# A change to a kernel

A Trainium2 kernel in raw Bass. Each change is traced through the code before it is run; then its result is given, and at the end why.

## The inputs

From the reference program:

~~~python
D_MODEL = 1024
BATCH = 1
SEQ = 512
DEPTH = 2
N_MIXERS = 2
N_GDN_LAYERS = (DEPTH + N_MIXERS - 1) // N_MIXERS
N_MLA_LAYERS = DEPTH // N_MIXERS
GDN_HEADS = 8
GDN_HEAD_DIM = 128
GDN_KEY_DIM = GDN_HEADS * GDN_HEAD_DIM
GDN_VALUE_DIM = GDN_HEADS * GDN_HEAD_DIM
GDN_CONV = 4
GDN_CHUNK = 64
GDN_IN = 2 * GDN_KEY_DIM + 2 * GDN_VALUE_DIM + 2 * GDN_HEADS
MLA_HEADS = 8
MLA_NOPE = 128
MLA_ROPE = 64
MLA_V = 128
MLA_Q_RANK = 384
MLA_KV_RANK = 256
MLA_IN = MLA_Q_RANK + MLA_KV_RANK + MLA_ROPE
ROPE_THETA = 10000.0
Q_BLOCK = 128
D_FF = ((8 * D_MODEL + 3 * 256 - 1) // (3 * 256)) * 256
N_MOD = 6
EPS = 1e-6
CHUNK = 64
MEM_LEN = 256
NEG_INF = -1e30
A_Q_HEADS = 8
A_KV_HEADS = 2
A_HEAD_DIM = 64
A_WINDOW = 128
A_WIN_CHUNKS = A_WINDOW // CHUNK
A_WIDTH = A_Q_HEADS * A_HEAD_DIM
B_HEADS = 4
B_KEY_DIM = 128
B_VAL_DIM = 128
B_WIDTH = B_HEADS * B_VAL_DIM
ROT_BASE = 10000.0
C_WIDTH = D_MODEL
C_CONV = 3
X_HEADS = 4
X_HEAD_DIM = D_MODEL // X_HEADS
ODD_IN = 4 * C_WIDTH
def setup_inputs(seed=0):
    out = dict(first_inputs(seed))
    for name, value in second_inputs(seed + 1).items():
        if name != "x":
            out[name + "_2"] = value
    return out
def setup_inputs(seed=0):
    import zlib
    import numpy as np
    out = dict(_drawn_inputs(seed))
    spreads = {}
    factors = {'gdn_norm_g': 3.212,
     'mla_q_norm_g': 8.0,
     'mla_kv_norm_g': 6.393,
     'e_norm_2': 5.453,
     'e_sink_2': 64.0,
     'o_norm_2': 17.451,
     'o_conv_b_2': 64.0,
     'c_norm_2': 8.0,
     'c_mem_norm_2': 8.0,
     'final_norm_2': 29.912}
    for name, (base, spread) in spreads.items():
        noise = np.random.default_rng([zlib.crc32(name.encode()), seed]).standard_normal(out[name].shape)
        drawn = base * np.exp(spread * noise) if base else spread * noise
        out[name] = __import__('jax').numpy.asarray(drawn.astype(out[name].dtype))
    for name, factor in factors.items():
        out[name] = (out[name] * factor).astype(out[name].dtype)
    return out
~~~

## The kernel

This version passes the check below. Parts that the changes do not touch are left out, as marked.

~~~python
from contextlib import ExitStack, contextmanager
import numpy as np
import concourse.bass as bass
from concourse import mybir
ALU = mybir.AluOpType
ACT = mybir.ActivationFunctionType
AX_X = mybir.AxisListType.X
F32 = mybir.dt.float32
F32R = mybir.dt.float32r
I32 = mybir.dt.int32
P = 128
T = 512
TT = T // P
# ... lines 14 to 21 left out
SILU = "silu_and_others"
LN_EXP = "natural_log_exp_and_others"
CHUNK = 64
HALF = 64
TABLES = ["ident", "ones", "upto", "decay_neg", "strict", "causal_neg", "band_neg0", "band_neg1"]
HALF_TABLES = ["ident64"] + [f"level{n}" for n in range(6)]
def tables():
    i = np.arange(P)
    row, col = i[:, None], i[None, :]
    t = {
        "ident": row == col,
        "ones": np.ones((P, P)),
        "upto": row <= col,
        "decay_neg": np.where(row <= col, 0.0, NEG),
        "strict": row < col,
        "causal_neg": np.where(col <= row, 0.0, NEG),
        "band_neg0": np.where((row >= CHUNK) & (col < CHUNK), NEG, 0.0),
        "band_neg1": np.where((row < CHUNK) & (col >= CHUNK), NEG, 0.0),
    }
    row, col = i[:, None] % HALF, i[None, 0:HALF]
    t["ident64"] = row == col
    for n in range(6):
        s = 1 << n
        below = (row // s == col // s + 1) & (col // s % 2 == 0)
        t[f"level{n}"] = (col // s == row // s + 1) & (row // s % 2 == 0) if n == 0 else below
# ... lines 47 to 59 left out
    inv_rope = (f(10000.0) ** (-np.arange(0, 64, 2, dtype=f) / f(64))).astype(f)
    cols = np.stack([np.tile(inv_rope, 4),
                     np.tile(np.repeat(np.array([1.0, -1.0], f), 32), 2)], 1).astype(f)
    return square, wide, cols
VEC_A = [("ada_b0", 48), ("ada_b1", 48), ("conv_w0", 8), ("conv_w1", 8), ("conv_w2", 8), ("conv_b", 8)]
# ... lines 65 to 71 stand in the diff
PLAN += [("e_kv", 2), ("e_a", 8), ("e_b", 16), ("e_out", 8)]
PLAN += [("x0", 24), ("x0_out", 8), ("o", 32), ("o_out", 8), ("x1", 24), ("x1_out", 8)]
SLAB0, USE0 = {}, {}
_s = _u = 0
# ... lines 76 to 82 stand in the diff
SS0 = [0] + [KD + 2 * r for r in range(9)]
UNIT0 = {"mla": 0, "e": 32, "x0": 64, "x1": 80}
PROB, PT = (8, 9), (10, 11)
VEC_ROWS = P + sum(n for _, n in VEC_B)
TWO_PI = 2 * np.pi
ADA_ROWS = 2
# ... lines 89 to 94 stand in the diff
class Own:
    def __init__(self, eng, sem):
        self.eng, self.sem, self.base, self.off, self.n = eng, sem, 0, 0, 0
    def __call__(self, ins):
        ins.then_inc(self.sem, 1)
        self.n += 1
        return self.n
    def settle(self, n=None):
        self.eng.wait_ge(self.sem, self.off + self.base + (self.n if n is None else n))
# ... lines 104 to 106 left out
    def each(self, i, per, count, start=0):
# ... lines 108 to 112 left out
        self.base, self.off, self.n = outer + per * count, 0, 0
def build(nc, a, out):
    ctx = ExitStack()
    with ctx:
        def sb(name, shape, dt=F32):
            return ctx.enter_context(nc.sbuf_tensor(name, shape, dt))
        def sem(name):
            return ctx.enter_context(nc.semaphore(name))
        xT = sb("xT", [P, KD, T])
        hH, hL = sb("hH", [P, KD, T], F32R), sb("hL", [P, KD, T], F32R)
        stage = [sb(f"stage{n}", [P, SLAB]) for n in range(2)]
        wH = [sb(f"wH{n}", [P, SLAB], F32R) for n in range(WSLOTS)]
        wL = [sb(f"wL{n}", [P, SLAB], F32R) for n in range(WSLOTS)]
        RA = sb("RA", [P, 24, T], F32R)
        yH, yL = RA[:, 0:8], RA[:, 8:16]
        uH, uL = RA[:, 0:8], RA[:, 8:16]
# ... lines 129 to 137 stand in the diff
        vraw, osq, ors, head_out = yt[:], A[:, 11], A[:, 10], A[:, 11]
        tab_cols = len(TABLES) * P + len(HALF_TABLES) * HALF
        tab = sb("tab", [P, tab_cols + 2 + 24 * 4])
        cols2, cw = tab[:, tab_cols:tab_cols + 2], tab[:, tab_cols + 2:].rearrange("p (n c) -> p n c", c=4)
        def table(name):
            if name in HALF_TABLES:
                at = len(TABLES) * P + HALF_TABLES.index(name) * HALF
                return tab[:, at:at + HALF]
# ... lines 146 to 149 left out
        at, col = 0, {}
        for group, base in ((VEC_A, 0), (VEC_B, P)):
            at = base
            for name, n in group:
                col[name] = vec[:, at:at + n]
                at += n
            assert at <= base + P
# ... lines 157 to 160 left out
        bc8 = sb("bc8", [P, 3, 8])
        tok = sb("tok", [P, 5, TT, 8])
        tmp8 = sb("tmp8", [P, 4, TT, 8])
        inv = sb("inv", [P, 2, TT * HALF])
        Xs, XTs, Ps = inv[:, 0], inv[:, 1], A[:, 12, 0:TT * HALF]
        S = sb("S", [P, 2, P])
# ... lines 167 to 169 left out
        banks = [ctx.enter_context(nc.psum_tensor(f"bank{n}", [P, T], F32)) for n in range(8)]
        acc, SS, B3, B4, B5, B6, B7 = banks[:2], banks[2], *banks[3:]
        rstd, tn = B6, (B4, B5)
        late, late2 = A[:, 17], A[:, 16]
        w_loaded = [sem(f"w_loaded{n}") for n in range(2)]
        w_high = sem("w_high")
# ... lines 176 to 182 stand in the diff
        turned, turned_out = sem("turned"), sem("turned_out")
        act_own, dve_own, pool_own = sem("act_own"), sem("dve_own"), sem("pool_own")
        x_ready, sq_ready, ss_done = sem("x_ready"), sem("sq_ready"), sem("ss_done")
        sq_summed = sem("sq_summed")
        fsq_ready, fsq_summed, fss_done, fvar_ready = (sem(n) for n in ("fsq_ready", "fsq_summed", "fss_done", "fvar_ready"))
        late_ready, pre_silu, post_silu = sem("late_ready"), sem("pre_silu"), sem("post_silu")
        rstd_ready, t_ready, hh_ready, h_ready = sem("rstd_ready"), sem("t_ready"), sem("hh_ready"), sem("h_ready")
        yt_ready, yh_ready, y_ready = sem("yt_ready"), sem("yh_ready"), sem("y_ready")
        mod_ready = sem("mod_ready")
        sc_ready, nm_ready, exp_done, pn_ready = sem("sc_ready"), sem("nm_ready"), sem("exp_done"), sem("pn_ready")
        tr_ready, pt_ready, pv_done = sem("tr_ready"), sem("pt_ready"), sem("pv_done")
        sil_ready, u_ready, vec_ready, f_norm = sem("sil_ready"), sem("u_ready"), sem("vec_ready"), sem("f_norm")
        r_vt, r_qk, r_vtok, r_sc, r_scm, r_pv, r_osq, r_oss, r_ors = (
            sem(f"r_{n}") for n in ("vt", "qk", "vtok", "sc", "scm", "pv", "osq", "oss", "ors"))
        x_memt, x_memp, x_memhi, x_vp, x_vtok, x_pv = (sem(f"x_{n}") for n in ("memt", "memp", "memhi", "vp", "vtok", "pv"))
        out_done, scaled_out = sem("out_done"), [sem(f"scaled_out{t}") for t in range(TT)]
        otok = A[:, 8:16].rearrange("p (t a) c -> p t (a c)", t=TT)
        g = {n: sem("g_" + n) for n in (
            "abT", "ab", "gates", "gsum", "conv", "silu", "sq", "ss", "rn", "rows", "kb", "qn", "dec", "erow", "gram", "ktr",
            "vtr", "xt", "x", "xq", "p_ps", "p", "xp", "tok", "v", "wt_ps", "wt", "v_ps", "vn", "s_ps", "s", "o_ps", "osq", "oss",
            "ors", "gs", "qd", "edec", "zab", "azb", "sp", "eb", "gexp")}
        m = {n: sem("m_" + n) for n in (
# ... lines 205 to 213 left out
            return w.rearrange("(k p) (n c) -> n p k c", p=P, c=cols)
        @block.sync
        def _(sp):
            def load(s, src, kc, cols=P):
                if s >= 2:
# ... lines 219 to 228 stand in the diff
                    load(SLAB0[name] + i, v[i], kc)
            def ffn_loads(f):
                gate, up = by_cols(a["ffn_w_gate"][f]), by_cols(a["ffn_w_up"][f])
                for part, (k0, n) in enumerate(PARTS):
                    s0 = SLAB0[f"f{f}{part}up"]
# ... lines 234 to 241 left out
            sp.dma_start(cbc[:], a["c"].broadcast_to((P, D))).then_inc(c_in, 16)
            sp.dma_start(A[:, 16, 0:P], a["vectors"][0:P, :]).then_inc(vec_in, 16)
            sp.dma_start(A[0:VEC_ROWS - P, 17, 0:P], a["vectors"][P:VEC_ROWS, :]).then_inc(vec_in, 16)
            sp.dma_start(tab[:], a["square"]).then_inc(small_in, 16)
            load_ada(0)
# ... lines 247 to 253 stand in the diff
                for j in range(4):
                    load(SLAB0["gdn"] + i * 4 + j, vin[i + 8 * j], KD)
            def head_ada(i):
                for n in range(ADA_HEAD + (3 * i + 1) // 2, ADA_HEAD + (3 * i + 4) // 2):
# ... lines 258 to 265 stand in the diff
                head_slabs(i + 1)
                head_ada(i)
            head_ada(7)
            residual_loads("gdn_out", a["gdn_w_out"][0], KD)
            ffn_loads(0)
# ... lines 271 to 276 left out
            for i in range(4):
                load(SLAB0["mla"] + i * 3, vq[i], 3, 256)
                load(SLAB0["mla"] + i * 3 + 1, vr[i], 3)
                load(SLAB0["mla"] + i * 3 + 2, vkv[i], 2, 512)
# ... lines 281 to 314 left out
            rows = out[0].rearrange("(t p) d -> t p d", p=P)
            for t in range(TT):
                sp.wait_ge(scaled_out[t], 1)
                sp.dma_start(rows[t], otok[:, t]).then_inc(out_done, 16)
            sp.wait_ge(out_done, 16 * TT)
        @block.gpsimd
        def _(pool):
            def split(s, n):
                raw, high, low = stage[s % 2], wH[s % WSLOTS], wL[s % WSLOTS]
                pool.wait_ge(w_loaded[s % 2], (s // 2 + 1) * 16)
                if s >= WSLOTS:
                    pool.wait_ge(slab_done, s - WSLOTS + 1)
# ... lines 327 to 336 stand in the diff
                    elif name[0] == "f" and name.endswith("down"):
                        split(SLAB0[name] + i, PARTS[int(name[2])][1] * P)
                    else:
                        split(SLAB0[name] + i, SLAB)
        @block.tensor
        def _(pe):
# ... lines 343 to 346 left out
            def halves(s, kc=KD, cols=P):
                return slab_view(wH[s % WSLOTS], kc, cols), slab_view(wL[s % WSLOTS], kc, cols)
            def product(bank, s, xh, xl, kc=KD, n=T, cols=P, at=0, first=True, last=True):
                h, l = halves(s, kc, cols)
                for k in range(kc):
                    c = slice(at, at + P)
# ... lines 353 to 356 left out
            def slab(s, slot, uses, xh, xl, kc=KD, n=T):
                pe.wait_ge(w_split, s + 1)
                free(slot, uses)
                product(acc[slot], s, xh, xl, kc, n).then_inc(slab_done, 1)
            def pair_chunks(s, uses, chunks):
                for c in chunks:
                    j, k = divmod(c, KD)
                    if k == 0:
                        pe.wait_ge(w_split, s + j + 1)
# ... lines 366 to 370 left out
                    if k == KD - 1:
                        mm.then_inc(slab_done, 1)
            def first_pair(which, s, uses, sums=None):
                pe.wait_ge(w_split, s + 2)
                free(0, uses)
                free(1, uses)
                for k in range(KD):
# ... lines 378 to 380 left out
                    for j in range(2):
# ... lines 382 to 385 left out
                        if k == KD - 1:
                            mm.then_inc(slab_done, 1)
# ... lines 388 to 395 left out
            def final_squares():
# ... lines 397 to 399 left out
                pe.matmul(B7[:], ones, tb[:, 0, :], start=False, stop=True).then_inc(fss_done, 1)
# ... lines 401 to 405 left out
            def out_turn(k):
# ... lines 407 to 409 left out
                turn_over((B4, B5)[k % 2], [A[:, k, t * P:(t + 1) * P] for t in range(TT)]).then_inc(turned, 1)
# ... lines 411 to 417 left out
            def residual(name, xh, xl, kc, ready, count, r=None, behind=None):
                s0, u0 = SLAB0[name], USE0[name]
                def turn(i, first=False):
                    for j in range(2):
                        if first and j == 0:
                            pe.wait_ge(w_split, s0 + 1)
                            free(0, u0 // 2)
                            for k in range(kc):
                                pe.wait_ge(ready, count - kc + k + 1)
# ... lines 427 to 430 left out
                            mm.then_inc(slab_done, 1)
# ... lines 432 to 453 left out
            pe.transpose(B3[:, 0:P], A[:, 16, 0:P], ident)
            rows = VEC_ROWS - P
            pe.transpose(B3[:, P:VEC_ROWS], A[0:rows, 17, 0:P], ident[0:rows, 0:rows]).then_inc(turned, 1)
            pe.wait_ge(x_in, 16)
            xtok = A[:, 0:8].rearrange("p (t a) c -> p t (a c)", t=TT)
            for k in range(KD):
                if k >= 2:
# ... lines 461 to 477 stand in the diff
                    pe.matmul(acc[j][:], h, hL[:, k, :], start=False, stop=False)
                    mm = pe.matmul(acc[j][:], l, hH[:, k, :], start=False, stop=k == KD - 1)
                    if k == KD - 1:
                        mm.then_inc(slab_done, 1)
            def gates_of_tokens():
                pe.wait_ge(g["abT"], 1)
                for t in range(TT):
                    mm = pe.transpose(B3[:, 16 * t:16 * t + 16], A[0:16, 12, t * P:(t + 1) * P], ident[0:16, 0:16])
                mm.then_inc(g["ab"], 1)
            def gate_sums():
                pe.wait_ge(g["gates"], 1)
                gflat = tok[:, 4].rearrange("p t h -> p (t h)")
                pe.matmul(B4[:, 0:32], table("upto"), gflat, start=True, stop=True)
                pe.matmul(B4[:, 32:64], ones, gflat, start=True, stop=True).then_inc(g["gsum"], 1)
            q, k_, v, gs0, E, dec, gs1, LT, kdec, XT, ktok, wT, Pm, vn = (A[:, n] for n in range(14))
            gs, attn = (gs0, gs1), dec
            def head_sums(i, chunks):
                for pair in range(2):
                    pair_chunks(SLAB0["gdn"] + i * 4 + 2 * pair, USE0["gdn"] // 2 + i * 2 + pair,
                                [c - 2 * KD * pair for c in chunks if c // (2 * KD) == pair])
            def head_squares(i):
                for j, bank in enumerate((B3, B7)):
                    pe.wait_ge(g["sq"], i * 2 + j + 1)
                    pe.matmul(bank[:], ones, sq[:, j, :], start=True, stop=True).then_inc(g["ss"], 1)
            def head_rows(i):
                if i:
                    pe.wait_ge(g["s"], i * 3)
                for t in range(TT):
                    pe.matmul(SS[:, t * P:(t + 1) * P], tok[:, 4, t, i:i + 1].broadcast_to((P, P)), table("upto"), start=True, stop=True)
                for t in range(TT):
                    mm = pe.matmul(B5[:, t * P:(t + 1) * P], tok[:, 1, t, i:i + 1].broadcast_to((P, P)), ident, start=True, stop=True)
                mm.then_inc(g["rows"], 1)
            def head(i, ahead):
# ... lines 511 to 540 left out
                for n in range(1, 6):
                    pe.wait_ge(g["x"], i * 6 + n)
                    blocks(B3, LT, own_block, Xs, half_block).then_inc(g["p_ps"], 1)
# ... lines 544 to 550 left out
                    blocks(B4, XTs, half_block, Ps, half_block, (0, 1) if n < 5 else (0,)).then_inc(g["xq"], 1)
# ... lines 552 to 563 left out
                pe.wait_ge(g["tok"], i + 1)
# ... lines 565 to 592 left out
                pe.matmul(B4[:], ones, osq, start=True, stop=True).then_inc(g["oss"], 1)
# ... lines 594 to 616 left out
            def attend(base, units, score, widths, pv, fill=None):
                for u in range(units + 2):
                    if u < units:
                        pe.wait_ge(exp_done, base + u + 1)
                        score(u, (B3, B4)[u % 2]).then_inc(sc_ready, 1)
# ... lines 622 to 634 left out
            def latent_q(i, n):
                if n == 0:
                    pe.wait_ge(w_split, SLAB0["mla"] + i * 3 + 1)
                free(n, USE0["mla"] // 2 + i * 3)
                product(acc[n], SLAB0["mla"] + i * 3, cqH, cqL, 3, cols=256, at=P * n).then_inc(slab_done if n else m["part"], 1)
            def latent_pair(i, ahead):
                u0, s0 = USE0["mla"] // 2 + i * 3, SLAB0["mla"] + i * 3
                pe.wait_ge(w_split, s0 + 2)
                pe.wait_ge(y_ready, i * 2 + 8)
                product(SS, s0 + 1, cqH, cqL, 3).then_inc(slab_done, 1)
                pe.wait_ge(w_split, s0 + 3)
                for n in range(2):
                    free(n, u0 + 1)
                    product(acc[n], s0 + 2, ckH, ckL, 2, cols=512, at=P * n).then_inc(m["part"], 1)
                for n in range(2):
# ... lines 650 to 658 left out
                    mm.then_inc(slab_done if n else m["part"], 1)
# ... lines 660 to 815 left out
        def _(act):
# ... lines 817 to 819 left out
            def inv_sqrt(ready, count, out, in_, mean, times=1.0, load=True):
                if load:
                    act.preload_act_table_set(LN_EXP)
                act.wait_ge(ready, count)
# ... lines 824 to 842 left out
            def residual(name, r, gain=None, final=None, out=False):
                u0 = USE0[name] // 2
                act.wait_ge(ss_done, SS0[r])
                for k in range(KD):
# ... lines 847 to 854 left out
                    if final is not None:
                        if k >= 2:
                            act.wait_ge(fsq_summed, k - 1)
                        act.activation(tb[:, 0 if k else 1, :], xT[:, k, :], ACT.Square, scale=final[:, k:k + 1]).then_inc(fsq_ready, 1)
# ... lines 859 to 870 left out
            def copy_sum(b, s, out, func=ACT.Copy, n=T, wait=slab_done):
# ... lines 872 to 885 left out
            for k in range(KD):
                act.wait_ge(turned, k + 2)
                act.activation(xT[:, k, :], (B4, B5)[k % 2][:], ACT.Copy).then_inc(x_ready, 1)
# ... lines 889 to 893 left out
            def head_sum(i, j):
                row, b = (q, k_, vraw)[j], j % 2
                act.wait_ge(slab_done, SLAB0["gdn"] + i * 4 + j + 1)
                act.activation(pads[:, j, 3:3 + T], acc[b][:], ACT.Copy)
                if i:
                    act.wait_ge(*((g["qd"], i), (g["ktr"], i), (g["vtr"], i))[j])
                act.activation(row, acc[b][:], ACT.Copy, scale=cw[:, j * 8 + i, 3:4]).then_inc(taken[b], 1)
            def head_silu(i, j):
                row = (q, k_, vraw)[j]
                act.wait_ge(g["conv"], i * 3 + j + 1)
                act.activation(row, row, ACT.Silu).then_inc(g["silu"], 1)
            def head_square(i, j):
                act.wait_ge(g["silu"], i * 3 + 2 - j)
                act.activation(sq[:, j, :], (k_, q)[j], ACT.Square).then_inc(g["sq"], 1)
            def head_rnorms(i):
                for j, (bank, times) in enumerate(((B3, 1.0), (B7, P ** -0.5))):
# ... lines 910 to 917 stand in the diff
            def head_end(i):
                inv_sqrt(g["oss"], i + 1, ors, B4[:], 1.0 / P, load=False).then_inc(g["ors"], 1)
                act.wait_ge(yt_ready, i + 1)
                high_y(i, i, head_out)
            def head(i, ahead):
                if ahead:
                    head_sum(i + 1, 0)
                    head_sum(i + 1, 1)
                act.preload_act_table_set(SILU)
                act.wait_ge(taken[1], USE0["gdn"] // 2 + i * 2 + 3)
                act.activation(gs[i % 2], gs[i % 2], ACT.Silu).then_inc(g["gs"], 1)
                if ahead:
                    head_silu(i + 1, 0)
                act.wait_ge(g["wt_ps"], i + 1)
                act.activation(wT, B3[:], ACT.Copy, scale=-1.0).then_inc(g["wt"], 1)
                for t in range(TT):
                    c = slice(t * P, (t + 1) * P)
                    act.wait_ge(g["v_ps"], i * 4 + t + 1)
                    act.activation(vn[:, c], B4[:, c], ACT.Copy).then_inc(g["vn"], 1)
                    if ahead:
                        if t == 0:
                            head_sum(i + 1, 2)
                            head_silu(i + 1, 1)
                        elif t == 1:
                            head_square(i + 1, 0)
                        elif t == 2:
                            head_square(i + 1, 1)
                if ahead:
                    head_silu(i + 1, 2)
                act.preload_act_table_set(LN_EXP)
# ... lines 948 to 954 stand in the diff
                head_sum(0, j)
            act.preload_act_table_set(LN_EXP)
            ab = B3[:, 0:64].rearrange("p (t h) -> p t h", h=16)
            act.wait_ge(g["azb"], 1)
            act.activation(tmp8[:, 0], ab[:, :, 8:16], ACT.Exp, scale=-1.0).then_inc(g["eb"], 1)
            act.wait_ge(par_in, 16)
            own(act.activation(bc8[:, 0, :], bc8[:, 0, :], ACT.Exp))
            act.wait_ge(g["azb"], 1)
# ... lines 963 to 982 stand in the diff
            residual("gdn_out", 1)
            norm("ffn0", modT[:, 24:32])
            ffn(0, 2)
            act.wait_ge(mod_ready, 2)
            norm("mix1", modT[:, 48:56])
            act.dma_start(A[:, 11].bitcast(I32), a["positions"].broadcast_to((P, T))).then_inc(wide_in, 16)
            act.dma_start(WIDE[:, 2:8], a["wide"].rearrange("p (a c) -> p a c", c=T)).then_inc(wide_in, 16)
            for j in range(5):
                if j == 3:
                    act.wait_ge(m["ang"], 2)
                    act.activation(WIDE[:, 1], A[:, 0], ACT.Sin).then_inc(m["sin"], 1)
                    act.activation(WIDE[:, 0], A[:, 1], ACT.Sin, scale=-1.0, bias=float(np.pi / 2)).then_inc(m["sin"], 1)
# ... lines 995 to 997 left out
            inv_sqrt(m["ss"], 3, tb[:, 0, :], B3[:], 1.0 / 384).then_inc(m["rs"], 1)
            inv_sqrt(m["ss"], 5, tb[:, 1, :], B4[:], 1.0 / 256, load=False).then_inc(m["rs"], 1)
            act.wait_ge(slab_done, SLAB0["mla_in"] + 6)
# ... lines 1001 to 1003 left out
            def attend(base, units, scale, widths, sink=None, pt=None, load=False):
                for u in range(units + 1):
                    if u < units:
                        n = widths[u] * P
                        if u == 0 and load:
                            act.preload_act_table_set(LN_EXP)
                        act.wait_ge(nm_ready, base + u + 1)
                        act.wait_ge(tr_ready, base + u + 1)
                        ins = act.activation(A[:, PROB[u % 2], 0:n], (B3, B4)[u % 2][:, 0:n], ACT.Exp, scale=scale,
# ... lines 1013 to 1027 left out
            for i in range(0, 4):
                for n in range(2):
                    copy_sum(n, SLAB0["mla"] + i * 3 if n else i * 4, qn[:, n], wait=slab_done if n else m["part"])
# ... lines 1031 to 1084 left out
            for i in range(0, 4):
# ... lines 1086 to 1092 left out
                inv_sqrt(r_oss, i + 1, tb[:, 1, :], B6[:], 1.0 / P).then_inc(r_ors, 1)
# ... lines 1094 to 1119 left out
            for i in range(0, 8):
                if i == 0:
                    act.preload_act_table_set(SILU)
# ... lines 1123 to 1128 left out
            act.preload_act_table_set(LN_EXP)
# ... lines 1130 to 1135 left out
        def _(dve):
# ... lines 1137 to 1139 left out
            def per_tile(col4):
                return col4.unsqueeze(2).broadcast_to((P, TT, P))
            def tiles(t):
                return t.rearrange("p (t c) -> p t c", c=P)
            def on_tiles(t, width=P):
# ... lines 1145 to 1153 stand in the diff
                    ins.then_inc(ada_summed, 1)
            def gain_of(n, gain, at):
                dve.wait_ge(ada_summed, (at + 8) // ADA_ROWS)
                own(dve.scalar_tensor_tensor(out=gainA[:, n], in0=modT[:, at:at + 8], scalar=1.0, in1=gain,
                                             op0=ALU.add, op1=ALU.mult))
            def norm(which, gain, shift):
# ... lines 1160 to 1165 left out
                def low(k, j):
                    dve.wait_ge(hh_ready, 8 * n + k + 1)
                    dve.scalar_tensor_tensor(out=hL[:, k, :], in0=tn[j][:], scalar=shift[:, k:k + 1],
                                             in1=hH[:, k, :].bitcast(F32), op0=ALU.add, op1=ALU.subtract).then_inc(h_ready, 1)
# ... lines 1170 to 1179 left out
            def residual(name, gate, r=None, gain=None, norm=None, final=False):
                s0, u0 = SLAB0[name], USE0[name]
                for k in range(KD):
                    dve.wait_ge(slab_done, s0 + k + 1)
                    dve.scalar_tensor_tensor(out=xT[:, k, :], in0=acc[k % 2][:], scalar=gate[:, k:k + 1], in1=xT[:, k, :],
                                             op0=ALU.mult, op1=ALU.add).then_inc(taken[k % 2], 1)
                    if gain is not None:
                        dve.wait_ge(hh_ready, KD * NORM_OF[norm] + k + 1)
                        dve.scalar_tensor_tensor(out=hL[:, k, :], in0=xT[:, k, :], scalar=gain[:, k:k + 1],
                                                 in1=hH[:, k, :].bitcast(F32), op0=ALU.mult, op1=ALU.subtract).then_inc(h_ready, 1)
                    if r is not None and 1 <= k < KD - 1:
# ... lines 1191 to 1193 left out
                        dve.tensor_tensor(sq[:, 1, :], sq[:, 1, :], sq[:, 0, :], ALU.add).then_inc(sq_summed, 1)
                    if final and 1 <= k < KD - 1:
# ... lines 1196 to 1198 left out
                        dve.tensor_tensor(tb[:, 1, :], tb[:, 1, :], tb[:, 0, :], ALU.add).then_inc(fsq_summed, 1)
            def scaled(b, s, out, by=late):
                dve.wait_ge(slab_done, s + 1)
                return dve.tensor_tensor(out, acc[b][:], by, ALU.mult)
            def low_y(n, chunk, src=None):
                dve.wait_ge(yh_ready, n + 1)
                dve.tensor_tensor(yL[:, chunk, :], yt[:] if src is None else src, yH[:, chunk, :].bitcast(F32),
                                  ALU.subtract).then_inc(y_ready, 1)
                dve.wait_ge(y_ready, n + 1)
            def ffn(f):
                for part, (k0, n) in enumerate(PARTS):
                    s0, u0 = SLAB0[f"f{f}{part}up"], USE0[f"f{f}{part}up"] // 2
                    for i in range(n):
# ... lines 1212 to 1216 left out
                        dve.wait_ge(slab_done, s0 + i * 2 + 2)
                        dve.tensor_tensor(A[:, 1], acc[1][:], A[:, 0], ALU.mult).then_inc(taken[1], 1)
                        dve.wait_ge(sil_ready, done)
                        dve.tensor_tensor(uL[:, i, :], A[:, 1], uH[:, i, :].bitcast(F32), ALU.subtract).then_inc(u_ready, 1)
                        dve.wait_ge(u_ready, done)
                    if part == 0:
                        dve.wait_ge(ada_summed, ADA_LAYER * (1 + f))
# ... lines 1224 to 1228 left out
            dve.tensor_copy(vec[:, 0:VEC_ROWS], B3[:, 0:VEC_ROWS]).then_inc(vec_ready, 1)
            dve.wait_ge(m["c"], 1)
            dve.wait_ge(vec_ready, 1)
            for n in range(ADA_HEAD):
                ada_sum(n)
# ... lines 1234 to 1266 stand in the diff
            q, k_, v, gs0, E, dec, gs1, LT, kdec, XT, ktok, wT, Pm, vn = (A[:, n] for n in range(14))
            gs, attn = (gs0, gs1), dec
            gl = chunk_decay
            def halves(t):
                return t.rearrange("p (t c) -> p t c", c=HALF)
            own(dve.memset(tiles(XT)[HALF:P, :, 0:HALF], 0.0))
            own.settle()
            def conv(i, j, taps):
                row = (q, k_, vraw)[j]
                if 2 in taps:
                    dve.wait_ge(taken[j % 2], USE0["gdn"] // 2 + i * 2 + j // 2 + 2)
                for tap in taps:
                    own.settle()
# ... lines 1280 to 1292 stand in the diff
                dve.tensor_tensor(Pm, B5[:], k_, ALU.mult).then_inc(g["kb"], 1)
                dve.wait_ge(g["rn"], i * 2 + 2)
                dve.tensor_tensor(q, q, tb[:, 1, :], ALU.mult).then_inc(g["qn"], 1)
            def head_end(i):
                dve.wait_ge(g["ors"], i + 1)
# ... lines 1298 to 1301 left out
            def ada_rows(i):
                for r in range(3 * i, 3 * i + 3):
                    ada_sum(ADA_HEAD + r // 2, (r % 2,))
            def head(i, ahead):
                dve.wait_ge(g["edec"], i + 1)
                dve.wait_ge(g["gram"], i * 2 + 1)
                own(dve.tensor_tensor(LT, B3[:], dec, ALU.mult))
# ... lines 1309 to 1313 left out
                dve.tensor_tensor(halves(XTs), on_tiles(table("ident64"), HALF), halves(XTs), ALU.subtract).then_inc(g["xt"], 1)
# ... lines 1315 to 1330 left out
                def between(n):
                    if n == 1:
                        dve.wait_ge(g["ktr"], i + 1)
                        kv_scaled(ktok, B7, 2).then_inc(g["tok"], 1)
# ... lines 1335 to 1350 left out
                for n in range(1, 6):
# ... lines 1352 to 1355 left out
                    rows = slice(0, P if n < 5 else HALF)
                    dve.wait_ge(g["x"], i * 6 + n)
                    dve.wait_ge(g["xq"], i * 5 + n)
                    dve.tensor_tensor(Xs[rows], Xs[rows], B4[rows, 0:TT * HALF], ALU.subtract).then_inc(g["x"], 1)
                    dve.wait_ge(g["xt"], i * 7 + n)
                    dve.wait_ge(g["xp"], i * 7 + n + 1)
                    if n < 5:
                        dve.tensor_tensor(XTs, XTs, B5[:, 0:TT * HALF], ALU.subtract).then_inc(g["xt"], 1)
                    else:
                        for b in range(2):
                            r = slice(HALF * b, HALF * b + HALF)
                            ins = own(dve.tensor_tensor(tiles(XT)[r, :, r], halves(XTs)[r], halves(B5[:, 0:TT * HALF])[r], ALU.subtract))
# ... lines 1368 to 1371 left out
                dve.tensor_copy(Ps[HALF:P], B3[HALF:P, 0:TT * HALF]).then_inc(g["p"], 1)
                if ahead:
                    conv(i + 1, 1, (0,))
# ... lines 1375 to 1377 left out
                for t in range(TT - 1):
# ... lines 1379 to 1382 left out
                    else:
                        dve.wait_ge(g["s"], i * 3 + t)
                        ins = dve.scalar_tensor_tensor(out=S[:, (t + 1) % 2, :], in0=S[:, t % 2, :], scalar=gl[:, t:t + 1],
                                                       in1=B5[:, c], op0=ALU.mult, op1=ALU.add)
                    ins.then_inc(g["s"], 1)
                    if ahead:
# ... lines 1389 to 1398 stand in the diff
            head_end(7)
            low_y(7, 7, head_out)
            gain_of(1, col["ffn0"], 32)
            residual("gdn_out", modT[:, 16:24], 1)
# ... lines 1403 to 1415 left out
            for unit in (8192.0, 1.0):
                magic = 1.5 * 2 ** 23 * unit
                own.settle()
                own(dve.tensor_scalar(turns, ang, float(1 / TWO_PI), magic, ALU.mult, ALU.add))
                own.settle()
                own(dve.tensor_scalar(turns, turns, magic, None, ALU.subtract))
                for piece in pieces_of(TWO_PI):
                    own.settle()
                    own(dve.scalar_tensor_tensor(out=ang, in0=turns, scalar=-piece, in1=ang, op0=ALU.mult, op1=ALU.add))
# ... lines 1425 to 1440 left out
            dve.wait_ge(slab_done, SLAB0["mla_in"] + 6)
            rotate(yt[:], A[:, 17], acc[1], WIDE[:, 0], WIDE[:, 1], 32, lambda ins: ins.then_inc(taken[1], 1))
# ... lines 1443 to 1446 left out
            for j in range(5):
# ... lines 1448 to 1452 left out
                dve.tensor_tensor(hL[:, j, :], A[:, j], hH[:, j, :].bitcast(F32), ALU.subtract).then_inc(m["clo"], 1)
# ... lines 1454 to 1476 left out
            for i in range(0, 4):
                dve.wait_ge(slab_done, SLAB0["mla"] + i * 3 + 2)
                rotate(yt[:], tb[:, 0, :], SS, WIDE[:, 0], WIDE[:, 1], 32, own)
                own.settle()
                dve.tensor_tensor(A[:, 2], yt[:], tb[:, 0, :], ALU.add).then_inc(m["q"], 1)
# ... lines 1482 to 1515 left out
            def memory_low(r):
                for n in range(4):
                    dve.wait_ge(x_memhi, r * 8 + 2 * n + 2)
                    for k in range(2):
                        f = 2 * n + k
                        dve.scalar_tensor_tensor(out=memL[:, f], in0=(B3, B7)[n % 2][:, k * MEM:(k + 1) * MEM],
                                                 scalar=col[f"cm{r}"][:, f:f + 1], in1=memH[:, f].bitcast(F32),
                                                 op0=ALU.mult, op1=ALU.subtract).then_inc(x_memt, 1)
            for i in range(0, 4):
                for j in range(2):
                    u = USE0["e_b"] // 2 + i * 2
                    dve.wait_ge(slab_done, SLAB0["e_b"] + i * 4 + j + 1)
                    rotate(A[:, j], tb[:, 0, :], acc[j], WIDE[:, 2], WIDE[:, 3], 64, lambda ins: ins.then_inc(taken[j], 1))
                    own.settle()
                    dve.wait_ge(taken[j], u + 2)
                    dve.tensor_tensor(A[:, j], A[:, j], tb[:, 0, :], ALU.add).then_inc(r_qk, 1)
# ... lines 1532 to 1536 left out
                for t in range(TT):
# ... lines 1538 to 1541 left out
                    dve.tensor_tensor(A[:, 5 + t % 2, 0:n], (B3, B4)[t % 2][:, 0:n], WIDE[:, 4 + i, 0:n], ALU.mult).then_inc(r_scm, 1)
# ... lines 1543 to 1549 left out
            def cross(r):
                def values(s):
                    for c in range(2):
                        dve.wait_ge(slab_done, s + c + 1)
# ... lines 1554 to 1578 left out
            for i in range(0, 8):
# ... lines 1580 to 1583 left out
                dve.wait_ge(slab_done, SLAB0["o"] + i * 4 + 3)
# ... lines 1585 to 1658 left out
~~~

## The check

Each version is built for the chip and then run in the instruction-level simulator with its race detector on. The run must end, and the outputs must be finite and agree with the reference within bounds. A version can fail by a data race, a semaphore race, a deadlock, NaN or inf, wrong values, a read of memory that it has not written, or a refusal by the build. The simulator fills memory that was never written with NaN and refuses most reads of bytes that still belong to an earlier tile.

## Change 1, to the kernel above

~~~diff
--- before.py
+++ after.py
@@ -65,7 +65,7 @@
 VEC_B = [("mix0", 8), ("mix1", 8), ("ffn0", 8), ("ffn1", 8), ("gdn_norm", 1), ("q_norm", 3),
          ("kv_norm", 2), ("final", 8), ("e_norm", 8), ("o_norm", 8), ("cn0", 8), ("cn1", 8),
          ("cm0", 8), ("cm1", 8), ("final2", 8)]
-PLAN = [("ab", 1), ("gdn", 32), ("gdn_out", 8)]
+PLAN = [("gdn", 32), ("gdn_out", 8)]
 PLAN += [(f"f{f}{h}{w}", n) for f in (0,) for h in range(3) for w, n in (("up", 2 * PARTS[h][1]), ("down", 8))]
 PLAN += [("mla_in", 6), ("mla", 12), ("mla_out", 8)]
 PLAN += [(f"f{f}{h}{w}", n) for f in (1,) for h in range(3) for w, n in (("up", 2 * PARTS[h][1]), ("down", 8))]
@@ -76,7 +76,7 @@
 for _name, _n in PLAN:
     SLAB0[_name], USE0[_name] = _s, _u
     _s += _n
-    _u += {"ab": 0, "mla": 24}.get(_name, _n)
+    _u += 24 if _name == "mla" else _n
 NORM_OF = {"mix0": 0, "ffn0": 1, "mix1": 2, "ffn1": 3, "e": 4, "x0": 5, "o": 6, "x1": 7}
 RUN_OF = {"mix0": 0, "ffn0": 1, "mix1": 2, "ffn1": 3, "e": 4, "x0": 5, "o": 6, "x1": 7, "out": 8}
 SUM0 = [0] + [6 * r for r in range(9)]
@@ -89,6 +89,8 @@
 ADA_HEAD = 8
 ADA_LAYER = 6 * D // (ADA_ROWS * P)
 ADA_FFN = 20
+ADA_SLOT = [n % 4 if n < ADA_HEAD else n % 2 for n in range(2 * ADA_LAYER)]
+ADA_NTH = [ADA_SLOT[:n + 1].count(ADA_SLOT[n]) for n in range(2 * ADA_LAYER)]
 ADA_EDGE = [ADA_FFN + j * (2 * ADA_LAYER - ADA_FFN) // FK for j in range(FK + 1)]
 WSLOTS = 3
 SLAB = KD * P
@@ -129,9 +131,10 @@
         memH = RA[:, 16:20].rearrange("p a (b t) -> p (a b) t", t=MEM)
         memL = RA[:, 20:24].rearrange("p a (b t) -> p (a b) t", t=MEM)
         WIDE = sb("WIDE", [P, 8, T])
-        adaw = [WIDE[:, 4 * n:4 * n + 4].rearrange("p (r a) t -> p r (a t)", r=ADA_ROWS) for n in range(2)]
         cbc = sb("cbc", [P, D])
         A = sb("A", [P, 18, T])
+        adaw = [t.rearrange("p (r a) t -> p r (a t)", r=ADA_ROWS) for t in (WIDE[:, 0:4], WIDE[:, 4:8], A[:, 8:12], A[:, 12:16])]
+        abH, abL = RA[:, 16, 0:2 * P], RA[:, 17, 0:2 * P]
         sq = sb("sq", [P, 2, T])
         tb = sb("tb", [P, 2, T])
         yt = sb("yt", [P, T])
@@ -176,7 +179,8 @@
         w_split = sem("w_split")
         slab_done = sem("slab_done")
         taken = [sem(f"taken{n}") for n in range(2)]
-        ada_loaded = [sem(f"ada_loaded{n}") for n in range(2)]
+        ada_loaded = [sem(f"ada_loaded{n}") for n in range(4)]
+        ab_in, ab_high, ab_split, ab_done = (sem(n) for n in ("ab_in", "ab_high", "ab_split", "ab_done"))
         ada_summed, c_in = sem("ada_summed"), sem("c_in")
         small_in, x_in, vec_in, par_in, wide_in, mem_in = (
             sem(n) for n in ("small_in", "x_in", "vec_in", "par_in", "wide_in", "mem_in"))
@@ -219,10 +223,10 @@
                     sp.wait_ge(w_split, s - 1)
                 sp.dma_start(slab_view(stage[s % 2], kc, cols), src).then_inc(w_loaded[s % 2], 16)
             def load_ada(n):
-                if n >= 2:
-                    sp.wait_ge(ada_summed, n - 1)
+                if n >= 4:
+                    sp.wait_ge(ada_summed, n - 3 if n < ADA_HEAD else n - 1)
                 rows = a["ada_t"][n // ADA_LAYER].rearrange("(n r p) k -> n p r k", p=P, r=ADA_ROWS)
-                sp.dma_start(adaw[n % 2], rows[n % ADA_LAYER]).then_inc(ada_loaded[n % 2], 16)
+                sp.dma_start(adaw[ADA_SLOT[n]], rows[n % ADA_LAYER]).then_inc(ada_loaded[ADA_SLOT[n]], 16)
             def residual_loads(name, w, kc):
                 v = by_cols(w)
                 for i in range(KD):
@@ -247,7 +251,7 @@
             sp.dma_start(A[:, 0:8].rearrange("p (t a) c -> p t (a c)", t=TT),
                          a["x"][0].rearrange("(t p) d -> p t d", p=P)).then_inc(x_in, 16)
             load_ada(1)
-            sp.dma_start(stage[0][:, 0:P], a["gdn_ab"]).then_inc(w_loaded[0], 16)
+            sp.dma_start(tb[:, 0, 0:P], a["gdn_ab"]).then_inc(ab_in, 16)
             sp.dma_start(bc8[:].rearrange("p n c -> p (n c)"), a["eights"].broadcast_to((P, 24))).then_inc(par_in, 16)
             vin = by_cols(win[:, 0:4 * D])
             def head_slabs(i):
@@ -258,8 +262,8 @@
                     load_ada(n)
             for n in range(2, ADA_HEAD):
                 load_ada(n)
-                if n % 2 == 0:
-                    j = n // 2 - 1
+                if n >= ADA_HEAD - 3:
+                    j = n - ADA_HEAD + 3
                     load(SLAB0["gdn"] + j, vin[8 * j], KD)
             load(SLAB0["gdn"] + 3, vin[24], KD)
             for i in range(0, 7):
@@ -327,10 +331,13 @@
                 pool.tensor_scalar(high[:, 0:n], raw[:, 0:n], 1.0, 0.0, ALU.mult, ALU.add).then_inc(w_high, 1)
                 pool.wait_ge(w_high, s + 1)
                 pool.tensor_tensor(low[:, 0:n], raw[:, 0:n], high[:, 0:n].bitcast(F32), ALU.subtract).then_inc(w_split, 1)
-            pool.memset(stage[0][:, P:2 * P], 0.0).then_inc(pool_own, 1)
+            pool.memset(tb[:, 0, P:2 * P], 0.0).then_inc(pool_own, 1)
             pool.wait_ge(pool_own, 1)
-            split(0, 2 * P)
-            for name, n in PLAN[1:]:
+            pool.wait_ge(ab_in, 16)
+            pool.tensor_scalar(abH, tb[:, 0, 0:2 * P], 1.0, 0.0, ALU.mult, ALU.add).then_inc(ab_high, 1)
+            pool.wait_ge(ab_high, 1)
+            pool.tensor_tensor(abL, tb[:, 0, 0:2 * P], abH.bitcast(F32), ALU.subtract).then_inc(ab_split, 1)
+            for name, n in PLAN:
                 for i in range(n):
                     if name == "mla":
                         split(SLAB0[name] + i, (3 * 256, 3 * P, 2 * 512)[i % 3])
@@ -461,17 +468,18 @@
                     pe.wait_ge(x_ready, k - 1)
                 turn_over((B4, B5)[k % 2], [xtok[:, t, k * P:(k + 1) * P] for t in range(TT)]).then_inc(turned, 1)
             norm_squares()
-            pe.wait_ge(w_split, 3)
+            pe.wait_ge(ab_split, 1)
+            pe.wait_ge(w_split, 2)
             free(0, USE0["gdn"] // 2)
             free(1, USE0["gdn"] // 2)
             for k in range(KD):
                 pe.wait_ge(h_ready, k + 1)
-                h, l = (w[0][:, 16 * k:16 * k + P] for w in (wH, wL))
+                h, l = (w[:, 16 * k:16 * k + P] for w in (abH, abL))
                 pe.matmul(B3[:], h, hH[:, k, :], start=k == 0, stop=False)
                 pe.matmul(B3[:], h, hL[:, k, :], start=False, stop=False)
                 mm = pe.matmul(B3[:], l, hH[:, k, :], start=False, stop=k == KD - 1)
                 if k == KD - 1:
-                    mm.then_inc(slab_done, 1)
+                    mm.then_inc(ab_done, 1)
                 for j in range(2):
                     h, l = (w[:, k, :] for w in halves(SLAB0["gdn"] + j))
                     pe.matmul(acc[j][:], h, hH[:, k, :], start=k == 0, stop=False)
@@ -910,8 +918,7 @@
                     inv_sqrt(g["ss"], i * 2 + j + 1, tb[:, j, :], bank[:], 1.0, times, load=False).then_inc(g["rn"], 1)
             def head_gate(i):
                 copy_sum(1, SLAB0["gdn"] + i * 4 + 3, gs[i % 2])
-            def head_start(i):
-                head_rnorms(i)
+            def head_decays(i):
                 act.wait_ge(g["dec"], i + 1)
                 act.activation(dec, dec, ACT.Exp).then_inc(g["edec"], 1)
                 act.activation(E, SS[:], ACT.Exp).then_inc(g["erow"], 1)
@@ -948,7 +955,8 @@
                 act.wait_ge(g["o_ps"], i + 1)
                 act.activation(osq, B6[:], ACT.Square).then_inc(g["osq"], 1)
                 if ahead:
-                    head_start(i + 1)
+                    head_rnorms(i + 1)
+                    head_decays(i + 1)
                     head_gate(i + 1)
                 head_end(i)
             for j in range(2):
@@ -963,20 +971,22 @@
             own(act.activation(tmp8[:, 3], tmp8[:, 2], ACT.Exp, scale=-1.0))
             own.settle()
             act.activation(tmp8[:, 3], tmp8[:, 3], ACT.Ln, bias=1.0).then_inc(g["sp"], 1)
+            act.preload_act_table_set(SILU)
+            for j in range(2):
+                head_silu(0, j)
+            for j in range(2):
+                head_square(0, j)
+            head_sum(0, 2)
+            head_gate(0)
+            head_silu(0, 2)
+            act.preload_act_table_set(LN_EXP)
             act.wait_ge(g["gsum"], 1)
             gc = B4[:, 0:32].rearrange("p (t h) -> p t h", h=8)
             act.activation(tmp8[:, 0], gc, ACT.Exp).then_inc(g["gexp"], 1)
             act.wait_ge(g["zab"], 2)
             act.activation(tok[:, 3], tok[:, 3], ACT.Exp).then_inc(g["gexp"], 1)
-            head_sum(0, 2)
-            head_gate(0)
-            act.preload_act_table_set(SILU)
-            for j in range(3):
-                head_silu(0, j)
-            for j in range(2):
-                head_square(0, j)
-            act.preload_act_table_set(LN_EXP)
-            head_start(0)
+            head_rnorms(0)
+            head_decays(0)
             for i in range(0, 7):
                 head(i, True)
             head(7, False)
@@ -1145,9 +1155,9 @@
                 return t.unsqueeze(1).broadcast_to((P, TT, width))
             def ada_sum(n, rows=range(ADA_ROWS)):
                 if 0 in rows:
-                    dve.wait_ge(ada_loaded[n % 2], (n // 2 + 1) * 16)
+                    dve.wait_ge(ada_loaded[ADA_SLOT[n]], ADA_NTH[n] * 16)
                 for row in rows:
-                    at, w = n * ADA_ROWS + row, adaw[n % 2][:, row]
+                    at, w = n * ADA_ROWS + row, adaw[ADA_SLOT[n]][:, row]
                     ins = dve.tensor_tensor_reduce(out=w, in0=w, in1=cbc[:], scale=1.0, scalar=vec[:, at:at + 1], op0=ALU.mult,
                                                    op1=ALU.add, accum_out=modT[:, at:at + 1])
                 if ADA_ROWS - 1 in rows:
@@ -1234,33 +1244,6 @@
             gain_of(0, col["mix0"], 8)
             dve.wait_ge(x_ready, KD)
             norm("mix0", gainA[:, 0], modT[:, 0:8])
-            ab = B3[:, 0:64].rearrange("p (t h) -> p t h", h=16)
-            dve.wait_ge(slab_done, 1)
-            dve.tensor_copy(A[0:16, 12], B3[0:16, :]).then_inc(g["abT"], 1)
-            dve.wait_ge(par_in, 16)
-            dve.wait_ge(g["ab"], 1)
-            own(dve.tensor_tensor(tmp8[:, 1], ab[:, :, 0:8], bc8[:, 1, :].unsqueeze(1).broadcast_to((P, TT, 8)), ALU.add))
-            own.settle()
-            own(dve.tensor_scalar(tmp8[:, 2], tmp8[:, 1], -1.0, None, ALU.mult))
-            own.settle()
-            dve.tensor_tensor(tmp8[:, 2], tmp8[:, 1], tmp8[:, 2], ALU.max).then_inc(g["azb"], 1)
-            dve.wait_ge(g["eb"], 1)
-            own(dve.tensor_scalar(tok[:, 1], tmp8[:, 0], 1.0, None, ALU.add))
-            own.settle()
-            own(dve.reciprocal(tok[:, 1], tok[:, 1]))
-            dve.wait_ge(g["sp"], 1)
-            own(dve.scalar_tensor_tensor(out=tmp8[:, 1], in0=tmp8[:, 1], scalar=0.0, in1=tmp8[:, 3], op0=ALU.max, op1=ALU.add))
-            own.settle()
-            dve.scalar_tensor_tensor(out=tok[:, 4], in0=tmp8[:, 1], scalar=-1.0,
-                                     in1=bc8[:, 0, :].unsqueeze(1).broadcast_to((P, TT, 8)),
-                                     op0=ALU.mult, op1=ALU.mult).then_inc(g["gates"], 1)
-            dve.wait_ge(g["gexp"], 1)
-            own(dve.tensor_copy(tok[:, 0], B4[:, 0:32].rearrange("p (t h) -> p t h", h=8)))
-            own.settle()
-            dve.tensor_tensor(tok[:, 3], B4[:, 32:64].rearrange("p (t h) -> p t h", h=8), tok[:, 0], ALU.subtract)\
-               .then_inc(g["zab"], 2)
-            dve.wait_ge(g["gexp"], 2)
-            own(dve.tensor_tensor(tok[:, 2], tok[:, 1], tmp8[:, 0], ALU.mult))
             pads = A[:, 14:18].rearrange("p a c -> p (a c)")[:, 0:3 * 516].rearrange("p (n c) -> p n c", n=3)
             own(dve.memset(pads[:, :, 0:3], 0.0))
             own.settle()
@@ -1280,13 +1263,14 @@
                     ins = dve.scalar_tensor_tensor(out=row, in0=pads[:, j, tap:tap + T], scalar=cw[:, j * 8 + i, tap:tap + 1],
                                                    in1=row, op0=ALU.mult, op1=ALU.add)
                     own(ins) if tap else ins.then_inc(g["conv"], 1)
-            def head_start(i):
+            def head_decay(i):
                 dve.wait_ge(g["rows"], i + 1)
                 for t in range(TT):
                     c = slice(t * P, (t + 1) * P)
                     ins = dve.scalar_tensor_tensor(out=dec[:, c], in0=SS[:, c], scalar=tok[:, 0, t, i:i + 1], in1=table("decay_neg"),
                                                    op0=ALU.subtract, op1=ALU.add)
                 ins.then_inc(g["dec"], 1)
+            def head_scaled(i):
                 dve.wait_ge(g["rn"], i * 2 + 1)
                 own(dve.tensor_tensor(k_, k_, tb[:, 0, :], ALU.mult))
                 own.settle()
@@ -1389,10 +1373,40 @@
                         conv(i + 1, 2, (2 - t,))
                 ada_rows(i)
                 if ahead:
-                    head_start(i + 1)
-            for j in range(3):
-                conv(0, j, (2, 1, 0))
-            head_start(0)
+                    head_decay(i + 1)
+                    head_scaled(i + 1)
+            ab = B3[:, 0:64].rearrange("p (t h) -> p t h", h=16)
+            dve.wait_ge(ab_done, 1)
+            dve.tensor_copy(A[0:16, 12], B3[0:16, :]).then_inc(g["abT"], 1)
+            conv(0, 0, (2, 1, 0))
+            dve.wait_ge(par_in, 16)
+            dve.wait_ge(g["ab"], 1)
+            own(dve.tensor_tensor(tmp8[:, 1], ab[:, :, 0:8], bc8[:, 1, :].unsqueeze(1).broadcast_to((P, TT, 8)), ALU.add))
+            own.settle()
+            own(dve.tensor_scalar(tmp8[:, 2], tmp8[:, 1], -1.0, None, ALU.mult))
+            own.settle()
+            dve.tensor_tensor(tmp8[:, 2], tmp8[:, 1], tmp8[:, 2], ALU.max).then_inc(g["azb"], 1)
+            conv(0, 1, (2, 1, 0))
+            dve.wait_ge(g["eb"], 1)
+            own(dve.tensor_scalar(tok[:, 1], tmp8[:, 0], 1.0, None, ALU.add))
+            own.settle()
+            own(dve.reciprocal(tok[:, 1], tok[:, 1]))
+            dve.wait_ge(g["sp"], 1)
+            own(dve.scalar_tensor_tensor(out=tmp8[:, 1], in0=tmp8[:, 1], scalar=0.0, in1=tmp8[:, 3], op0=ALU.max, op1=ALU.add))
+            own.settle()
+            dve.scalar_tensor_tensor(out=tok[:, 4], in0=tmp8[:, 1], scalar=-1.0,
+                                     in1=bc8[:, 0, :].unsqueeze(1).broadcast_to((P, TT, 8)),
+                                     op0=ALU.mult, op1=ALU.mult).then_inc(g["gates"], 1)
+            conv(0, 2, (2, 1, 0))
+            dve.wait_ge(g["gexp"], 1)
+            own(dve.tensor_copy(tok[:, 0], B4[:, 0:32].rearrange("p (t h) -> p t h", h=8)))
+            dve.tensor_tensor(tok[:, 3], B4[:, 32:64].rearrange("p (t h) -> p t h", h=8), tok[:, 0], ALU.subtract)\
+               .then_inc(g["zab"], 2)
+            dve.wait_ge(g["gexp"], 2)
+            own(dve.tensor_tensor(tok[:, 2], tok[:, 1], tmp8[:, 0], ALU.mult))
+            own.settle()
+            head_decay(0)
+            head_scaled(0)
             for i in range(0, 7):
                 head(i, True)
             head(7, False)
~~~

### Trace

1. The hunks, in order.
- `PLAN` loses `("ab", 1)`: every slab index drops by one, and `USE0` stays the same.
- `ADA_SLOT` and `ADA_NTH` are new. `adaw` has four slots, the new ones being A[:,8:12] and A[:,12:16]. `abH`/`abL` are RA[:,16] and RA[:,17].
- There are now four `ada_loaded` semaphores, and `ab_in`, `ab_high`, `ab_split`, `ab_done` are new.
- `load_ada` has new waits. gdn_ab now goes to `tb[:,0]`. The head slab loads are paired with ada loads 5, 6, 7.
- Pool splits ab outside the slab rotation. PE waits `ab_split` and `w_split` 2, and increments `ab_done`.
- ACT: `head_start` is divided, and the silu, square, v and gate work moves ahead of `gexp`.
- DVE: `ada_sum` has new indices, the gate block moves after the function definitions with conv calls between its parts, and `head_start` is divided in two.

2. Does the ada rotation overwrite a live slot? For n=0..7 the slots are 0,1,2,3,0,1,2,3. Load 4 waits `ada_summed` 1 and load 7 waits 4, which are the previous users 0 and 3. Load 8 goes to slot 0, last used by 4, and waits 7. Load 9 goes to slot 1, last used by 5, and waits 8. `ADA_NTH` is 1 for n=0, 2 for n=4 and 3 for n=8, so `ADA_NTH[n] * 16` counts the loads into that slot's own semaphore. The slots hold.

3. Do slots 2 and 3 in A meet other users? xtok takes A[:,0:8] and the vector staging takes 16 and 17, so both are disjoint. ACT writes pads (A14 on) in `head_sum` after `slab_done`. That needs `h_ready` from DVE's norm, which follows `gain_of(0, col["mix0"], 8)` with its wait for `ada_summed` 8. The copy to `A[0:16, 12]` is on DVE after the same wait. The slots are free by then.

4. Is the ab operand complete? DMA writes columns 0 to 127 of `tb[:,0]`, and pool's memset writes 128 to 255 and is waited for. `ab_in` 16 precedes the first read, `ab_high` precedes the subtraction, and PE waits `ab_split`. The last slice at k=7 is 112:240, inside 256. The operands are SBUF only, as Pool needs. Whether the left-out norm body touches `tb` is not visible.

5. Are the slab counts right? PE needs slabs 0 and 1 split, which is `w_split` 2. The load of slab 2 waits `w_split` 1, and slab 3's load waits 2. Pool's split of slab 3 waits `slab_done` 1, given by gdn slab 0. `ab_done` is a separate semaphore, so `slab_done` matches `SLAB0["gdn"]` = 0. The counts agree.

6. Can the new ACT and DVE orders block each other? For the counts of `taken`: head 7 waits `taken[1]` >= 0 + 14 + 3 = 17 although head sums and gates make 16 increments, so the passing code has one initial increment. Then `conv(0,0)` needs 2, meaning after `head_sum(0,0)`; `conv(0,1)` needs `taken[1]` 2; `conv(0,2)` needs `taken[0]` 3, meaning after `head_sum(0,2)`.
- DVE: abT, conv 0, azb, conv 1, waits eb and sp, gates, conv 2, waits `gexp` 1, zab, waits `gexp` 2, `head_decay`, `head_scaled`.
- ACT: sums 0 and 1, waits azb, eb, sp, silu 0 (conv 1), silu 1 (conv 2), squares, sum 2, gate, silu 2 (conv 3), waits gsum, `gexp`, waits zab, `gexp`, rnorms, decays.
- Silu 1 needs conv 2, which needs only azb and `taken[1]`. Gates needs only eb and sp. Sum 2 releases conv 2's taps, and silu 2 follows. gsum comes from PE after gates.

No cycle appears between these two. PE's call order here is left out; neither its squares nor its gate sums wait on something ACT or DVE gives only afterwards.

7. Do values survive the interleaving? `head_square(0, 0)` reads k_ after `silu` 2, and `head_square(0, 1)` reads q after `silu` 1. B3 holds the ab transposes until azb. The squares' sum into B3 needs `sq`, which needs silu 1, conv 1 and so azb, so B3 is free by then. ACT writes `tmp8[:,0]` at `gexp` 1, after gsum and gates, while DVE's earlier read of it for `tok[:, 1]` is settled before gates. B4 is read by DVE only after `gexp` 1, which ends ACT's read.

8. The moved gate block is compared line by line for its waits. Removed text:
`own(dve.tensor_copy(tok[:, 0], B4[:, 0:32]...))`, then `own.settle()`, then `dve.tensor_tensor(tok[:, 3], B4[:, 32:64]..., tok[:, 0], ALU.subtract)`.
Added text: the same copy and then directly the `tensor_tensor`. The `own.settle()` between them is gone. Does something else order them? The copy increments only `dve_own`. The last settle on it lies in `conv(0, 2, ...)` and covers earlier counts. The wait for `gexp` 1 precedes the copy. The next waits, `gexp` 2 and the later `own.settle()`, follow the subtraction. So `tok[:, 0]` is written by one DVE instruction and read in full by the very next one with no semaphore wait between.

9. Could queue order on the Vector engine close this? The Trainium skill, in its page "VectorE: DVE Perf Modes", states that the drain does not make a same-engine read-after-write safe and that a following instruction has been measured reading stale values; a semaphore is needed. The operand has 32 elements per partition, so the whole copy sits in the tail of the pipeline. Nothing intervenes, so the suspicion stands on every schedule.

10. The rest of the tail: `tok[:, 2]` reads `tok[:, 1]`, settled before gates, and `tmp8[:, 0]`, covered by `gexp`. The added `own.settle()` after it covers `tok[:, 0]` for `head_decay`. In head 0's `head_scaled`, `rn` orders `tb`. ACT's `tok[:, 3]` exponent waits `zab` 2. These are ordered.

11. Weighing: steps 2 to 7 find the buffers, counts and order sound as far as printed. The unordered pair in step 8 is certain and comes early, before any head finishes. The forecast is that the race detector reports the read of `tok[:, 0]` by the subtraction against the write of the preceding `tensor_copy`, before any value comparison.

Verdict before the run: it fails with a data race (chance of passing: 4 in 100).

### Result

The version failed with a data race.

~~~text
RaceCondition: Single-core race (core 0)
READ(tok) without proper synchronization with prior op WRITE(tok) which is DVE instruction #72, but this READ is only synchronized with DVE instructions through #71.
Prior Instruction I-16732 : DVE TensorCopy wait:S[g_gexp]>=1 out=[dt.float32@tok_set:[[160, 128], [1, 32]]] in=[dt.float32@bank4_set:[[512, 128], [1, 32]]]  update:S[dve_own]++1
Current Instruction I-16733 : DVE TensorTensor out=[dt.float32@tok_set+96:[[160, 128], [1, 32]]] in=[dt.float32@bank4_set+32:[[512, 128], [1, 32]], dt.float32@tok_set:[[160, 128], [1, 32]]] op=AluOpType.subtract  update:S[g_zab]+=2
  Fi
~~~

## Trying a fix

Step 8 found this fault: I-16732 is the `tensor_copy` into `tok[:, 0]`, DVE instruction #72, and I-16733 the subtraction, synchronized only through #71. The repair tried here restores the dropped `own.settle()` between them. The other moved gate lines kept their settles; the message is cut after "Fi".

~~~diff
--- before.py
+++ after.py
@@ -1401,4 +1401,5 @@
             dve.wait_ge(g["gexp"], 1)
             own(dve.tensor_copy(tok[:, 0], B4[:, 0:32].rearrange("p (t h) -> p t h", h=8)))
+            own.settle()
             dve.tensor_tensor(tok[:, 3], B4[:, 32:64].rearrange("p (t h) -> p t h", h=8), tok[:, 0], ALU.subtract)\
                .then_inc(g["zab"], 2)
~~~

The wait covers the copy's own increment of `dve_own`, so the subtraction starts after the write has landed. No count changes, and a wait on an instruction already issued on the same engine cannot block. The remaining risk is a second fault behind the first, in left-out PE code or in head 0's start. The printed waits for `rows`, `rn` and `gexp` order that part, so a pass is likely. Chance of passing: 88 in 100.

The patched version passed the check.

The run confirms that the restored `own.settle()` removes the reported race and that no second fault hid behind it in this check; the patched version was not run on a chip. The patch cures the fault: the subtraction now waits on `dve_own` for the copy. The rest of the change stays. Any other wait that covers the copy would serve as well, so restoring `own.settle()` is not the only repair.

## Why change 1 failed

Before the change, `own.settle()` stood between copy and subtraction and protected the same pair. The deciding rule is the one that step 9 takes from the Trainium skill's page on VectorE: queue order on that engine does not make such a read safe. The page gives a semaphore wait, one Vector instruction in between, or forced strict ordering as what removed the stale reads; here neither a wait nor an instruction stands between the pair, and the race detector asks for the wait. A run on a chip could give wrong values, since a stale `tok[:, 0]` would spoil `tok[:, 3]`; no run shown here tells how much would be stale.

The trace in hindsight. The forecast was right. Step 8 decided it, by comparing the moved block with the removed one and finding the settle gone; it holds.

Step 7 is false in one reason: B3 is not done with at `azb`, because ACT's `act.activation(tmp8[:, 0], ab[:, :, 8:16], ACT.Exp, scale=-1.0)` reads it after waiting for `azb`. The squares that PE waits for come later than that read in ACT's own order, and the run of the patched version reports no race there, so the step's conclusion stands for the simulator.

Step 6 rested partly on left-out lines: it says that PE's "call order here is left out" and still concludes that PE waits on nothing given afterwards; its initial increment of `taken[1]` is inferred from 17 awaited against 16 made. Step 4 leaves the norm body's use of `tb` open. Step 9 carries the page's measurements, of a `[P,1]` scalar operand and of about the last 32 bf16 columns of a tile, over to a 32-element fp32 copy, so its sentence on the tail of the pipeline is an inference; for the check a wait or an explicit drain is needed, and its "a semaphore is needed" is stricter than what removed the stale reads on the chip.

The pass of the patched version settles the open points of steps 4 and 6 for the simulator only.

To carry over. When a block of Vector instructions is moved and retyped between other work, compare it line by line with the removed text, and for each read of what an earlier Vector instruction wrote, find the semaphore wait or explicit drain that covers that write, since the check does not accept queue order on that engine in its place.
